# A change to a kernel

A Trainium2 kernel in raw Bass. Each change is traced through the code before it is run; then its result is given, and at the end why.

## The inputs

From the reference program:

~~~python
D_MODEL = 2048
BATCH = 1
SEQ = 256
DEPTH = 2
A_WIDTH = D_MODEL // 2
B_WIDTH = D_MODEL - A_WIDTH
A_GROUPS = 8
A_GROUP_DIM = A_WIDTH // A_GROUPS
CHUNK = 128
CONV_WIDTH = 3
ATTN_HEAD_DIM = 128
ATTN_HEADS = D_MODEL // ATTN_HEAD_DIM
DILATED_BRANCHES = ((128, 1), (512, 4), (2048, 16))
ATTN_BLOCK = 128
ROPE_THETA = 10000.0
FFN_DIM = 4 * D_MODEL
N_EVEN = (DEPTH + 1) // 2
N_ODD = DEPTH // 2
RMS_EPS = 1e-6
LN_EPS = 1e-5
ROPE_DIM = 64
Q_BLOCK = 128
NORM_EPS = 1e-6
NEG_INF = -1e30
DA_HEADS = 4
DA_QK_DIM = 64
DA_V_DIM = 128
DA_WIDTH = DA_HEADS * DA_V_DIM
DA_SUBLN_EPS = 1e-5
SW_HEADS = 16
SW_KV_HEADS = 2
SW_HEAD_DIM = 64
SW_WINDOW = 128
SW_WIDTH = SW_HEADS * SW_HEAD_DIM
SW_KV_WIDTH = SW_KV_HEADS * SW_HEAD_DIM
MLA_HEADS = 4
MLA_NOPE_DIM = 128
MLA_ROPE_DIM = 64
MLA_V_DIM = 128
MLA_Q_RANK = 512
MLA_KV_RANK = 512
MLA_WIDTH = MLA_HEADS * MLA_V_DIM
D_MIX = DA_WIDTH + SW_WIDTH + MLA_WIDTH
D_IN = 5952
_drawn_inputs = setup_inputs
def setup_inputs(seed=0):
    out = dict(first_inputs(seed))
    for name, value in second_inputs(seed + 1).items():
        if name != "x":
            out[name + "_2"] = value
    return out
def setup_inputs(seed=0):
    import zlib
    import numpy as np
    out = dict(_drawn_inputs(seed))
    spreads = {}
    factors = {'pre_norm_w_2': 3.189,
     'post_norm_w_2': 4.845,
     'diff_lambda_q1_2': 3.382,
     'diff_lambda_k1_2': 3.653,
     'diff_lambda_q2_2': 8.0,
     'diff_lambda_k2_2': 4.761,
     'diff_subln_w_2': 8.0,
     'sink_logits_2': 7.836,
     'mla_q_norm_w_2': 8.0,
     'mla_kv_norm_w_2': 8.0}
    for name, (base, spread) in spreads.items():
        noise = np.random.default_rng([zlib.crc32(name.encode()), seed]).standard_normal(out[name].shape)
        drawn = base * np.exp(spread * noise) if base else spread * noise
        out[name] = jnp.asarray(drawn.astype(out[name].dtype))
    for name, factor in factors.items():
        out[name] = (out[name] * factor).astype(out[name].dtype)
    return out
~~~

## The kernel

This version passes the check below. Parts that the changes do not touch are left out, as marked.

~~~python
import math
import numpy as np
import concourse.bass as bass
from concourse import mybir
from contextlib import ExitStack
F32 = mybir.dt.float32
F32R = mybir.dt.float32r
I32 = mybir.dt.int32
ACT = mybir.ActivationFunctionType
ALU = mybir.AluOpType
AXIS_X = mybir.AxisListType.X
P = 128
TOKENS = 256
TB = TOKENS // P
D = 2048
KB = D // P
UNITS = 16
LAYERS = 2
A_BLOCKS = 8
HEADS = 16
FFN_QUARTERS = 4
DA_HEADS, SW_BLOCKS, MLA_HEADS = 4, 8, 4
N_MIX0 = 5 * A_BLOCKS
N_OUT = KB
N_MLP = FFN_QUARTERS * 2 * KB
N_QKV = 3 * HEADS
N_DA = 4 * DA_HEADS
N_KV = 4
N_SW = 2 * SW_BLOCKS
N_LATENT = 8
N_MLA = 2 * MLA_HEADS
N_LAYER2 = N_DA + N_KV + N_SW + N_LATENT + N_MLA + N_OUT
C_MIX0 = 0
C_OUT0 = C_MIX0 + N_MIX0
C_MLP0 = C_OUT0 + N_OUT
C_QKV = C_MLP0 + N_MLP
C_OUT1 = C_QKV + N_QKV
C_MLP1 = C_OUT1 + N_OUT
# ... lines 39 to 44 stand in the diff
LN_EPS = 1e-5
SUBLN_EPS = 1e-5
MASKED = -1e30
NORM_GROUPS = [(0, 1), (1, 1)] + [(b, 2) for b in range(2, KB, 2)]
STAT_AT, SPREAD_AT = 0, 6
LATE = 4
LATENT = 4
COLS = 3 * P
NORMS = 6
G_PRE = 0
G_POST = G_PRE + NORMS * KB
CONV = G_POST + NORMS * KB
Q_NORM = CONV + 3 * A_BLOCKS
KV_NORM = Q_NORM + LAYERS * LATENT
SUBLN = KV_NORM + LAYERS * LATENT
SINK = SUBLN + LAYERS
INV_FREQ = SINK + LAYERS * 16
SIGN = INV_FREQ + 1
LAM_INIT = SIGN + 1
N_COLS = LAM_INIT + 2 * LAYERS
def squares_pre(n):
    return 2 * KB * n
def squares_post(n):
    return 2 * KB * n + KB
def build(nc, stream, x_t, columns, lambdas, w_spatial, b_spatial, positions, tables, out):
    ctx = ExitStack()
    with ctx:
        def sb(name, shape, dt=F32):
            return ctx.enter_context(nc.sbuf_tensor(name, shape, dt))
        sems = {}
        def sem(name):
            if name not in sems:
                sems[name] = ctx.enter_context(nc.semaphore(name))
            return sems[name]
        with nc.sbuf_tensor("raw", [P, 4, UNITS * P], F32) as raw:
            pass
        w_low = sb("w_low", [P, 4, UNITS * P], F32R)
        w_high = sb("w_high", [P, 4, UNITS * P], F32R)
        xs = sb("xs", [P, KB, 2, TOKENS], F32R)
        with nc.sbuf_tensor("x_squares", [P, KB, TOKENS], F32) as x_squares:
            pass
        inner = sb("inner", [P, KB, 2, TOKENS], F32R)
# ... lines 87 to 89 left out
        with nc.sbuf_tensor("latent", [P, 2 * LATENT, 2, TOKENS], F32R) as latent:
# ... lines 91 to 150 left out
        acc = [psum_bank(f"acc{i}") for i in range(4)]
        score = [psum_bank(f"score{i}") for i in range(2)]
        head_out = psum_bank("head_out")
        extra = psum_bank("extra")
        landed = [sem(f"landed_{s}") for s in range(4)]
        high_ready, low_ready = sem("high_ready"), sem("low_ready")
        product_done, summed = sem("product_done"), sem("summed")
        def dyn(t, i):
            return t[:, i] if isinstance(i, int) else t[:, bass.ds(i, 1)].rearrange("p a b -> p (a b)")
        def dyn2(t, i, part):
            if isinstance(i, int):
                return t[:, i, part]
            return t[:, bass.ds(i, 1), part].rearrange("p a b -> p (a b)")
        def dyn_col(t, i):
            return t[:, i:i + 1] if isinstance(i, int) else t[:, bass.ds(i, 1)]
        def column(i):
            return dyn_col(col, i)
        def latent_gain(l, i):
            return column((Q_NORM if i < LATENT else KV_NORM - LATENT) + i + LATENT * l)
        def at(value):
            return max(value, 0) if isinstance(value, int) else value
        block = ctx.enter_context(nc.Block())
        @block.sync
        def _(sp):
            def load(c, s):
                sp.dma_start(raw[:, s, :], stream[c] if isinstance(c, int)
                             else stream[bass.ds(c, 1)].rearrange("a p n -> (a p) n")).then_inc(landed[s], 16)
            sp.dma_start(col[:, :], columns).then_inc(sem("columns_landed"), 16)
            half = UNITS * P // 2
            for part in range(4):
                b = part * KB // 4
                sp.dma_start(h[:, b:b + KB // 4, :], x_t[:, b:b + KB // 4, :]).then_inc(sem(f"x_landed_{part}"), 16)
                if part == 0:
                    sp.dma_start(raw[:, 0, 0:half], stream[0, :, 0:half]).then_inc(sem("first_landed"), 16)
                if part == 1:
                    sp.dma_start(raw[:, 0, half:], stream[0, :, half:]).then_inc(landed[0], 16)
            for s in range(1, 4):
                load(s, s)
            sp.dma_start(consts[:, :], tables).then_inc(sem("tables_landed"), 16)
            sp.dma_start(spatial, w_spatial).then_inc(sem("spatial_landed"), 16)
# ... lines 191 to 215 stand in the diff
                sp.wait_ge(sem("h_ready"), KB * (NORMS - 1) + b + KB // 4)
                sp.dma_start(out[:, b:b + KB // 4, :], h[:, b:b + KB // 4, :]).then_inc(sem("out_written"), 16)
            sp.wait_ge(sem("out_written"), 4 * 16)
        @block.tensor
        def _(pe):
            def high_unit(s, kt, x):
                nc.tensor.matmul(acc[s][:, :], w_high[:, s, kt * P:(kt + 1) * P], x[:, kt, :, :],
                                 start=(kt == first_of[0]), stop=False, skip_group_check=True)
            first_of = [0]
# ... lines 225 to 254 stand in the diff
                pe.wait_ge(summed, c - 3)
                for kt in range(KB):
                    for part in range(2):
                        nc.tensor.matmul(whole, w_high[:, s, kt * P:(kt + 1) * P], x[:, kt, part, :],
                                         start=(kt == 0 and part == 0), stop=False)
                pe.wait_ge(low_ready, c + 1)
                for kt in range(KB):
                    mm = nc.tensor.matmul(whole, w_low[:, s, kt * P:(kt + 1) * P], x[:, kt, 0, :],
                                          start=False, stop=(kt == KB - 1))
                mm.then_inc(product_done, 1)
                pe.wait_ge(sem("square_added"), squares_post(m) + KB - 1)
                column_sums(sum_sq[:, :], True, False)
            def product_first(c, n):
                pe.wait_ge(high_ready, c + 3)
                pe.wait_ge(low_ready, c + 3)
                pe.wait_ge(summed, c - 1)
                pe.wait_ge(sem("xs_high"), KB * n + 1)
                for s in range(3):
                    nc.tensor.matmul(acc[s][:, 0:TOKENS], w_high[:, s, 0:P], xs[:, 0, 0, :], start=True, stop=False,
                                     skip_group_check=True)
                    low_unit(s, 0, xs, False)
                pe.wait_ge(sem("xs_ready"), KB * n + 1)
                for s in range(3):
                    nc.tensor.matmul(acc[s][:, TOKENS:], w_high[:, s, 0:P], xs[:, 0, 1, :], start=False, stop=False,
                                     skip_group_check=True)
                first_of[0] = None
                for kt in range(1, KB):
                    pe.wait_ge(sem("xs_ready"), KB * n + kt + 1)
                    for s in range(3):
                        high_unit(s, kt, xs)
                        mm = low_unit(s, kt, xs, kt == KB - 1)
                        if kt == KB - 1:
                            mm.then_inc(product_done, 1)
            def product_early(c, split0, late, order=None, hooks=None):
                order = order or list(range(KB))
                early = KB - late
                first_of[0] = order[0]
                for s in range(3):
                    pe.wait_ge(high_ready, c + s + 1)
                    pe.wait_ge(summed, c + s - 3)
                    for i, kt in enumerate(order[:early]):
                        if hooks and early * s + i in hooks:
                            hooks[early * s + i]()
                        if s == 0:
                            pe.wait_ge(sem("inner_ready"), split0 + i + 1)
                        high_unit(s, kt, inner)
                for s in range(3):
                    pe.wait_ge(low_ready, c + s + 1)
                    for kt in order[:early]:
                        low_unit(s, kt, inner, False)
                    for i, kt in enumerate(order[early:]):
                        if s == 0:
                            pe.wait_ge(sem("inner_ready"), split0 + early + i + 1)
                        high_unit(s, kt, inner)
                    for kt in order[early:]:
                        mm = low_unit(s, kt, inner, kt == order[-1])
                    mm.then_inc(product_done, 1)
            def column_sums(part, first, last):
                for n in range(TB):
                    mm = nc.tensor.matmul(extra[:, TOKENS + n:TOKENS + n + 1], part[:, n * P:(n + 1) * P],
                                          ones[:, 0:1], start=(first and n == 0), stop=last, skip_group_check=True)
                return mm
            def sum_over_features(part, done):
                column_sums(part, True, True).then_inc(sem(done), 1)
            def spread(r):
                pe.wait_ge(sem("root_ready"), r + 1)
                for n in range(TB):
                    mm = nc.tensor.matmul(extra[:, n * P:(n + 1) * P], root_of[:, n:n + 1].to_broadcast([P, P]), ident,
                                          start=True, stop=True, skip_group_check=True)
                mm.then_inc(sem("spread_done"), 1)
            def stat_pre(n, copied):
                pe.wait_ge(sem("scale_ready"), at(copied))
                pe.wait_ge(sem("square_added"), squares_pre(n) + KB)
                sum_over_features(sum_sq[:, :], "stat_done")
            def stat_post(m, r):
                pe.wait_ge(sem("squared"), squares_post(m) + KB)
                column_sums(sq[:, 1, :], False, True).then_inc(sem("square_added"), 1)
                spread(r)
            def scores(u, bank, pairs, q_ready):
                q_ready()
                pe.wait_ge(sem("prob_t_ready"), at(u - 1))
                for (lo, hi, t0) in ((0, P, 0), (P, COLS, P)):
                    for i, (q, k) in enumerate(pairs):
                        mm = nc.tensor.matmul(score[bank][:, lo:hi], q[:, t0:t0 + P], k[:, 0:hi - lo],
                                              start=(i == 0), stop=(i == len(pairs) - 1))
                mm.then_inc(sem("scores_done"), 1)
            def turn_prob(u, bank, count=1):
                pe.wait_ge(sem("prob_ready"), u + count)
                for lo, to in ((0, 0), (P, P), (2 * P, 2 * P)):
                    mm = nc.tensor.transpose(score[bank][:, to:to + P], prob[:, bank, lo:lo + P], ident)
                mm.then_inc(sem("prob_turned"), count)
            def turn_value(v, o):
                pe.wait_ge(sem("v_scaled"), v + 1)
                pe.wait_ge(sem("out_read"), at(o))
                for n in range(TB):
                    mm = nc.tensor.transpose(head_out[:, TOKENS + n * P:TOKENS + (n + 1) * P],
                                             v_t[:, n * P:(n + 1) * P], ident)
                mm.then_inc(sem("v_turned"), 1)
            def weigh(u, bank, values, o, v=None, part=(0, P), count=1, last=True):
                pe.wait_ge(sem("prob_t_ready"), u + count)
                if v is not None:
                    pe.wait_ge(sem("v_ready"), v + 1)
                pe.wait_ge(sem("out_read"), at(o))
                a, b = part
                nc.tensor.matmul(head_out[a:b, 0:TOKENS], values[:, 0, a:b], prob_t[:, bank, 0:TOKENS],
                                 start=True, stop=False, skip_group_check=True)
                mm = nc.tensor.matmul(head_out[a:b, P:TOKENS], values[:, 1, a:b], prob_t[:, bank, TOKENS:COLS],
# ... lines 362 to 370 stand in the diff
                product(c0 + 3, 3, inner)
                with pe.Fori(1, KB // 4 - 1) as i:
                    for s in range(4):
                        product(c0 + 4 * i + s, s, inner)
                last_products(c0 + KB - 4, m)
            def mlp_section(c0, split0, n, r, m):
                def quarter(q, first, last):
                    c = c0 + 2 * KB * q
                    if first:
                        product_first(c, n)
                        product(c + 3, 3, xs, hooks={STAT_AT: lambda: stat_pre(n, n), SPREAD_AT: lambda: spread(r)})
                    with pe.Fori(int(first), KB // 4) as i:
                        for s in range(4):
                            product(c + 4 * i + s, s, xs)
                    c = c + KB
                    product_early(c, split0 + KB * q, LATE)
                    product(c + 3, 3, inner)
                    with pe.Fori(1, KB // 4 - int(last)) as i:
                        for s in range(4):
                            product(c + 4 * i + s, s, inner)
                    if last:
                        last_products(c + KB - 4, m)
                quarter(0, True, False)
                with pe.Fori(1, FFN_QUARTERS - 1) as q:
                    quarter(q, False, False)
                quarter(FFN_QUARTERS - 1, False, True)
            pe.wait_ge(sem("first_high"), 1)
            for part in range(2):
                if part:
                    pe.wait_ge(high_ready, 1)
                for kt in range(part * KB // 2, (part + 1) * KB // 2):
                    pe.wait_ge(sem("xs_ready"), kt + 1)
                    high_unit(0, kt, xs)
                pe.wait_ge(low_ready if part else sem("first_low"), 1)
                for kt in range(part * KB // 2, (part + 1) * KB // 2):
                    mm = low_unit(0, kt, xs, kt == KB - 1)
            mm.then_inc(product_done, 1)
            def stat_of_input():
                pe.wait_ge(sem("tables_landed"), 16)
# ... lines 410 to 412 left out
            product(1, 1, xs)
            product(2, 2, xs, hooks={12: stat_of_input})
            def turn_av(j):
                pe.wait_ge(sem("av_gelu"), j + 1)
                pe.wait_ge(sem("av_copied"), at(j))
                for n in range(TB):
                    mm = nc.tensor.transpose(head_out[:, n * P:(n + 1) * P], (q_t, k_t)[j % 2][:, n * P:(n + 1) * P],
                                             ident)
                mm.then_inc(sem("av_turned"), 1)
            product(3, 3, xs, hooks={2: lambda: spread(0), 14: lambda: turn_av(0)})
            product(4, 0, xs, hooks={4: lambda: turn_av(1), 14: lambda: turn_av(2)})
            for j in range(5, A_BLOCKS):
                product(j, j % 4, xs, hooks={14: lambda: turn_av(j - 2)})
            def mix(j):
                pe.wait_ge(sem("av_staged"), j + 1)
                pe.wait_ge(sem("mix_read"), at(j))
                for n in range(TB):
                    mm = nc.tensor.matmul(head_out[:, n * P:(n + 1) * P], v_nat[:, n, :], dyn(spatial, j),
                                          start=True, stop=True, skip_group_check=True)
                mm.then_inc(sem("mix_done"), 1)
            def gating(j, first):
                c = A_BLOCKS + 4 * j
                product(c, 0, xs, hooks={12: lambda: turn_av(A_BLOCKS - 2)} if first else None)
# ... lines 436 to 438 left out
                product(c + 1, 1, xs)
                product(c + 2, 2, xs)
                product(c + 3, 3, xs, hooks={12: lambda: mix(j)})
            gating(0, True)
            with pe.Fori(1, A_BLOCKS) as j:
                gating(j, False)
            out_section(C_OUT0, 0, 2, 0, order=[b for j in range(A_BLOCKS) for b in (A_BLOCKS + j, j)])
            stat_post(0, 1)
            mlp_section(C_MLP0, 16, 1, 2, 1)
            stat_post(1, 3)
            def dilated_scores(hd, bank):
                def ready():
                    pe.wait_ge(sem("rotated"), 2 * hd + 2)
                scores(hd, bank, [(q_t, k_t)], ready)
            def dilated(i, first):
                for g in range(4):
# ... lines 455 to 457 left out
                    if lone:
                        product_first(c, 2)
                        product(c + 3, 3, xs, hooks={STAT_AT: lambda: stat_pre(2, 2), SPREAD_AT: lambda: spread(4)})
                        continue
                    second = first and g == 1
                    if not second:
                        product(c, s, xs)
                        turn_value(hd - 1, hd - 1)
                        turn_prob(hd - 1, (g - 1) % 2)
                    product(c + 1, (s + 1) % 4, xs, hooks={8: lambda: dilated_scores(0, 0)} if second else None)
# ... lines 468 to 472 left out
                    product(c + 2, (s + 2) % 4, xs, hooks={8: turns} if second else None)
# ... lines 474 to 477 left out
            with pe.Fori(1, HEADS // 4) as i:
# ... lines 479 to 482 left out
            out_section(C_OUT1, 80, 1, 2, hooks={
                20: last_dilated_turns, 34: lambda: weigh(HEADS - 1, 1, v_nat, HEADS - 1, v=HEADS - 1)})
            stat_post(2, 5)
            mlp_section(C_MLP1, 96, 3, 6, 3)
            for l in range(LAYERS):
                c0, u0, o0, v0, r0 = C_LAYER2 + N_LAYER2 * l, 16 + 28 * l, 16 + 16 * l, 16 + 9 * l, 8 + 8 * l
                rot0 = 32 + 22 * l
                stat_post(3 + l, r0 - 1)
                def diff_scores(hd):
                    def ready():
                        pe.wait_ge(sem("rotated"), rot0 + 2 * hd + 2)
                    for j in range(2):
                        a = j * (P // 2)
                        scores(u0 + 2 * hd + j, j, [(q_t[a:a + P // 2, :], k_t[a:a + P // 2, :])], ready)
# ... lines 497 to 505 left out
                def differential(hd):
                    c = c0 + 4 * hd
                    product(c, 0, xs)
                    diff_turns(hd - 1)
                    product(c + 1, 1, xs)
                    diff_weigh(hd - 1)
                    product(c + 2, 2, xs)
                    diff_scores(hd)
                    diff_stat(hd - 1)
                    product(c + 3, 3, xs)
                    spread(r0 + hd)
                product_first(c0, 4 + l)
                product(c0 + 3, 3, xs, hooks={STAT_AT: lambda: stat_pre(4 + l, 4 + 7 * l), SPREAD_AT: lambda: spread(r0)})
                product(c0 + 4, 0, xs, hooks={8: lambda: diff_scores(0)})
                product(c0 + 5, 1, xs, hooks={12: lambda: diff_turns(0)})
                product(c0 + 6, 2, xs)
# ... lines 522 to 524 left out
                product(c0 + 7, 3, xs)
                spread(r0 + 1)
                with pe.Fori(2, DA_HEADS) as hd:
                    differential(hd)
                c, hd = c0 + N_DA, DA_HEADS - 1
                product(c, 0, xs)
                diff_turns(hd)
                product(c + 1, 1, xs)
                diff_weigh(hd)
                product(c + 2, 2, xs)
# ... lines 535 to 537 left out
                product(c + 3, 3, xs, units=1)
# ... lines 539 to 545 left out
                def window(i, first):
                    for g in range(2):
                        b, c = 2 * i + g, c0 + N_DA + N_KV + 4 * i + 2 * g
                        lone = first and g == 0
                        product(c, 2 * g, xs, hooks={15: lambda: spread(r0 + DA_HEADS)} if lone else None)
                        product(c + 1, 2 * g + 1, xs, hooks=None if lone else {14: lambda: window_turns(b - 1)})
                        if not lone:
                            window_weigh(b - 1)
                        def ready():
                            pe.wait_ge(sem("rotated"), rot0 + 11 + b)
                        for j in range(2):
                            a = j * (P // 2)
                            scores(u0 + 8 + 2 * b + j, j, [(q_t[a:a + P // 2, :], kw_t[a:a + P // 2, :])], ready)
                window(0, True)
                with pe.Fori(1, SW_BLOCKS // 2) as i:
                    window(i, False)
                def latent_stat(i):
                    pe.wait_ge(sem("latent_squared"), 2 * LATENT * l + i + 1)
                    pe.wait_ge(sem("scale_ready"), 9 + 7 * l + i // LATENT)
                    for n in range(TB):
                        mm = nc.tensor.matmul(extra[:, TOKENS + n:TOKENS + n + 1], latent_sq[:, i % 2, n * P:(n + 1) * P],
                                              ones[:, 0:1], start=(i % LATENT == 0 and n == 0),
                                              stop=(i % LATENT == LATENT - 1), skip_group_check=True)
                    mm.then_inc(sem("latent_counted"), 1)
                c = c0 + N_DA + N_KV + N_SW
                for i in range(N_LATENT):
                    hooks = {1: {14: lambda: window_turns(SW_BLOCKS - 1)}, LATENT + 2: {4: lambda: spread(r0 + 5)}}
                    product(c + i, i % 4, xs, hooks=hooks.get(i))
# ... lines 574 to 579 left out
                def latent_products(c, s, hd):
                    s2 = (s + 2) % 4
                    where = [acc[s][:, 0:TOKENS], acc[s][:, TOKENS:], acc[s2][:, 0:TOKENS], acc[s2][:, TOKENS:]]
                    base = [0, LATENT, LATENT, 0]
                    pe.wait_ge(high_ready, c + 1)
                    pe.wait_ge(summed, c - 1 + int(hd == 0))
                    pe.wait_ge(sem("latent_ready"), 2 * LATENT * (l + 1))
                    for m in range(4):
                        for kt in range(LATENT):
                            w = w_high[:, s, (LATENT * m + kt) * P:(LATENT * m + kt + 1) * P]
                            for part in range(2):
                                nc.tensor.matmul(where[m], w, latent[:, base[m] + kt, part, :],
                                                 start=(m % 2 == 0 and kt == 0 and part == 0), stop=False,
                                                 skip_group_check=True)
                    pe.wait_ge(low_ready, c + 1)
                    for m in range(4):
                        for kt in range(LATENT):
                            w = w_low[:, s, (LATENT * m + kt) * P:(LATENT * m + kt + 1) * P]
                            mm = nc.tensor.matmul(where[m], w, latent[:, base[m] + kt, 0, :], start=False,
                                                  stop=(kt == LATENT - 1), skip_group_check=True)
                    mm.then_inc(product_done, 1)
                def mla_turns(hd):
                    turn_value(v0 + 5 + hd, o0 + 12 + hd)
                    turn_prob(u0 + 24 + hd, hd % 2)
                def mla_weigh(hd):
                    weigh(u0 + 24 + hd, hd % 2, v_nat, o0 + 12 + hd, v=v0 + 5 + hd)
                def mla_scores(hd):
                    a = (hd % 2) * (P // 2)
                    def ready():
                        pe.wait_ge(sem("rotated"), rot0 + 19 + hd)
                        pe.wait_ge(sem("nope_ready"), MLA_HEADS * l + hd + 1)
                    scores(u0 + 24 + hd, hd % 2, [(q_t, k_t), (qr_t[a:a + P // 2, :], kr_t[a:a + P // 2, :])], ready)
                c = c + N_LATENT
                for hd in range(MLA_HEADS):
                    hooks = {15: lambda: mla_scores(hd - 1)} if hd else {
                        4: lambda: latent_stat(N_LATENT - 2), 12: lambda: latent_stat(N_LATENT - 1)}
                    if hd > 1:
                        hooks[9] = lambda: mla_weigh(hd - 2)
                    product(c + 2 * hd, (2 * hd) % 4, xs, hooks=hooks)
                    if hd == 0:
                        spread(r0 + 6)
                    latent_products(c + 2 * hd + 1, (2 * hd + 1) % 4, hd)
                    if hd:
                        mla_turns(hd - 1)
                hd = MLA_HEADS - 1
                out_section(c + N_MLA, 160 + KB * l, 2, 4 + l, hooks={
                    9: lambda: mla_weigh(hd - 1), 14: lambda: mla_scores(hd), 34: lambda: mla_turns(hd),
                    41: lambda: mla_weigh(hd)})
            stat_post(NORMS - 1, 23)
        @block.scalar
        def _(act):
            def high(c, s, units=UNITS):
                act.wait_ge(landed[s], (c - s) * 4 + 16)
                nc.scalar.activation(w_high[:, s, 0:units * P], raw[:, s, 0:units * P], ACT.Copy)\
                    .then_inc(high_ready, 1)
            def ahead(c, s, units=UNITS):
                high(c + AHEAD, (s + AHEAD) % 4, units)
            def square(src, k, s, ready):
                ready()
                act.wait_ge(sem("square_added"), at(k - 1))
                nc.scalar.activation(sq[:, s % 2, :], src, ACT.Square).then_inc(sem("squared"), 1)
            def input_high(n, b):
                nc.scalar.activation(xs[:, b, 0, :], h[:, b, :], ACT.Copy,
                                     scale=column(G_PRE + KB * n + b)).then_inc(sem("xs_high"), 1)
            def norm_input(n, c):
                for b in range(KB):
                    act.wait_ge(sem("h_ready"), KB * (n - 1) + b + 1)
                    input_high(n, b)
                    square(h[:, b, :], squares_pre(n) + b, b, lambda: None)
                high(c + 3, 3)
            def gain(m, b):
                act.wait_ge(sem("squared"), squares_post(m) + b + 1)
                nc.scalar.activation(dyn(branch, b), dyn(branch, b), ACT.Copy, scale=column(G_POST + KB * m + b))\
                    .then_inc(sem("gained"), 1)
            def out_section(c0, m, more=True):
                def one(i, s):
                    c = c0 + 4 * i + s
                    if more or not isinstance(i, int) or not s:
                        ahead(c, s)
                    square(dyn(branch, 4 * i + s), squares_post(m) + 4 * i + s, s,
                           lambda: act.wait_ge(summed, c + 1))
                    gain(m, 4 * i + s)
                def last(b, s):
                    if more:
                        ahead(c0 + b, s)
                    square(acc[s][:, 0:TOKENS], squares_post(m) + b, s,
                           lambda: act.wait_ge(product_done, c0 + b + 1))
                    nc.scalar.activation(branch[:, b, :], acc[s][:, 0:TOKENS], ACT.Copy,
                                         scale=column(G_POST + KB * m + b)).then_inc(sem("gained"), 1)
                with act.Fori(0, KB // 4 - 1) as i:
                    for s in range(4):
                        one(i, s)
                for s in range(3):
                    one(KB // 4 - 1, s)
                last(KB - 1, 3)
            def split_high(src, b, s):
                act.wait_ge(sem("source_ready"), src + 1)
                nc.scalar.activation(dyn2(inner, b, 0), source[:, s, :], ACT.Copy).then_inc(sem("inner_high"), 1)
            def mlp_section(c0, src0, m, after_first=None):
                def quarter(q, first, last):
# ... lines 680 to 688 left out
                    with act.Fori(int(first), KB // 4) as i:
                        up_four(i, False)
                    def one(i, s):
# ... lines 692 to 694 left out
                        if last:
                            square(dyn(branch, b), squares_post(m) + b, s,
                                   lambda: act.wait_ge(sem("down_added"), 3 * KB * (m // 2) + 2 * KB + b + 1))
                            if isinstance(b, int) and b == KB - 2:
                                ahead(c + 1, s + 1)
                            gain(m, b)
                    with act.Fori(0, KB // 4 - int(last)) as i:
# ... lines 702 to 712 left out
                with act.Fori(1, FFN_QUARTERS - 1) as q:
                    quarter(q, False, False)
                quarter(FFN_QUARTERS - 1, False, True)
            def swap(rot, c, s, half):
                act.wait_ge(summed, c + 1)
# ... lines 718 to 724 left out
            def exp_scores(u, bank, sink=None):
                act.wait_ge(sem("negmax_ready"), u + 1)
                for t, (lo, hi) in enumerate(((0, P), (P, COLS))):
# ... lines 728 to 743 left out
            half = UNITS * P // 2
            for b in range(KB):
# ... lines 746 to 748 left out
                if b == 3:
                    act.wait_ge(sem("first_landed"), 16)
                    nc.scalar.activation(w_high[:, 0, 0:half], raw[:, 0, 0:half], ACT.Copy).then_inc(sem("first_high"), 1)
                if b == 7:
                    act.wait_ge(landed[0], 16)
                    nc.scalar.activation(w_high[:, 0, half:], raw[:, 0, half:], ACT.Copy).then_inc(high_ready, 1)
# ... lines 755 to 794 left out
            with act.Fori(1, A_BLOCKS) as j:
                gating(j, False)
            out_section(C_OUT0, 0)
            norm_input(1, C_MLP0)
# ... lines 799 to 804 left out
            mlp_section(C_MLP0, 16, 1, tables_and_lambdas)
            norm_input(2, C_QKV)
            def head_high(hd):
                act.wait_ge(sem("head_done"), hd + 1)
                nc.scalar.activation(dyn2(inner, hd, 0), head_out[:, 0:TOKENS], ACT.Copy)\
# ... lines 810 to 828 left out
            with act.Fori(1, HEADS // 4) as i:
# ... lines 830 to 833 left out
            out_section(C_OUT1, 2)
            norm_input(3, C_MLP1)
            mlp_section(C_MLP1, 80, 3)
            for l in range(LAYERS):
                c0, u0, o0, v0 = C_LAYER2 + N_LAYER2 * l, 16 + 28 * l, 16 + 16 * l, 16 + 9 * l
# ... lines 839 to 868 left out
                with act.Fori(1, DA_HEADS) as hd:
                    differential(hd, False)
                c, hd = c0 + N_DA, DA_HEADS - 1
                ahead(c, 0, units=1)
# ... lines 873 to 885 left out
                def window(i, first):
                    for g in range(2):
                        b, c = 2 * i + g, c0 + N_DA + N_KV + 4 * i + 2 * g
# ... lines 889 to 900 left out
                with act.Fori(1, SW_BLOCKS // 2) as i:
                    window(i, False)
                c = c0 + N_DA + N_KV + N_SW
                for i in range(N_LATENT):
# ... lines 905 to 907 left out
                    act.wait_ge(sem("latent_scaled"), N_LATENT * l + i + 1)
                    nc.scalar.activation(latent[:, i, 0, :], scaled[:, i % 2, :], ACT.Copy,
                                         scale=latent_gain(l, i)).then_inc(sem("latent_high"), 1)
                    if i > 1:
                        act.wait_ge(sem("latent_counted"), N_LATENT * l + i - 1)
# ... lines 913 to 916 left out
                c = c + N_LATENT
                for hd in range(MLA_HEADS):
# ... lines 919 to 925 left out
                    act.wait_ge(product_done, c + 2 * hd + 2)
                    act.wait_ge(sem("rot_sin"), rot0 + 18 + hd)
                    exchange(acc[(s + 3) % 4][:, TOKENS:], 32)
# ... lines 929 to 937 left out
                out_section(c + N_MLA, 4 + l, l < LAYERS - 1)
        @block.gpsimd
        def _(pool):
# ... lines 941 to 971 left out
            for l in range(LAYERS):
# ... lines 973 to 980 left out
        def _(dve):
            V = nc.vector
            def low(c, s, units=UNITS):
                dve.wait_ge(high_ready, c + 1)
                V.tensor_tensor(w_low[:, s, 0:units * P], raw[:, s, 0:units * P], w_high[:, s, 0:units * P],
                                ALU.subtract).then_inc(low_ready, 1)
            def ahead(c, s, units=UNITS):
                low(c + AHEAD, (s + AHEAD) % 4, units)
            def sum_halves(c, s, to=None):
                dve.wait_ge(product_done, c + 1)
                V.tensor_reduce(y[:, s % 2, :] if to is None else to, acc[s][:, :].rearrange("p (a t) -> p t a", a=2),
                                AXIS_X, ALU.add)\
                    .then_inc(summed, 1)
            def scale_by(to, c, s, scale, done):
                dve.wait_ge(summed, c + 1)
# ... lines 996 to 1010 left out
            def norm(m, n, r, c):
# ... lines 1012 to 1014 left out
                for i, (b, width) in enumerate(NORM_GROUPS):
# ... lines 1016 to 1028 left out
                if c is not None:
                    dve.wait_ge(summed, c - 1)
                    V.tensor_copy(unused, acc[3][:, 0:TB]).then_inc(summed, 1)
# ... lines 1032 to 1038 left out
            def split_low(split, b, s):
                dve.wait_ge(sem("inner_high"), split + 1)
                V.tensor_tensor(dyn2(inner, b, 1), source[:, s, :], dyn2(inner, b, 0), ALU.subtract)\
                    .then_inc(sem("inner_ready"), 1)
            def out_section(c0, more=True):
                def one(i, s):
                    c = c0 + 4 * i + s
                    sum_halves(c, s, dyn(branch, 4 * i + s))
                    if more or not isinstance(i, int) or not s:
                        ahead(c, s)
                with dve.Fori(0, KB // 4 - 1) as i:
# ... lines 1050 to 1055 left out
            def mlp_section(c0, split0, up0):
                def quarter(q, first, last):
# ... lines 1058 to 1073 left out
                    with dve.Fori(int(first), KB // 4) as i:
                        up_four(i, False)
                    def one(i, s):
# ... lines 1077 to 1080 left out
                        else:
                            sum_halves(c, s)
                            dve.wait_ge(summed, c + 1)
# ... lines 1084 to 1086 left out
                    with dve.Fori(0, KB // 4 - int(last)) as i:
                        for s in range(4):
                            one(i, s)
                    if last:
# ... lines 1091 to 1094 left out
                        dve.wait_ge(product_done, c + 1)
                        V.tensor_tensor(branch[:, KB - 1, :], branch[:, KB - 1, :], acc[3][:, 0:TOKENS], ALU.add)\
                            .then_inc(sem("down_added"), 1)
                quarter(0, True, False)
                with dve.Fori(1, FFN_QUARTERS - 1) as q:
                    quarter(q, False, False)
                quarter(FFN_QUARTERS - 1, False, True)
            def rotate_cos(c, s, table):
                dve.wait_ge(summed, c + 1)
# ... lines 1104 to 1111 left out
            def mask_max(u, bank, mask, scale, neg_sink=None):
# ... lines 1113 to 1117 left out
                for t, (lo, hi) in enumerate(((0, P), (P, COLS))):
# ... lines 1119 to 1124 left out
            def normalise(u, bank, sink=None):
# ... lines 1126 to 1132 left out
                for t, (lo, hi) in enumerate(((0, P), (P, COLS))):
# ... lines 1134 to 1136 left out
            half = UNITS * P // 2
            for b in range(KB):
                xs_low(0, b)
                if b == 3:
                    dve.wait_ge(sem("first_high"), 1)
                    V.tensor_tensor(w_low[:, 0, 0:half], raw[:, 0, 0:half], w_high[:, 0, 0:half], ALU.subtract)\
                        .then_inc(sem("first_low"), 1)
                if b == 7:
                    dve.wait_ge(high_ready, 1)
                    V.tensor_tensor(w_low[:, 0, half:], raw[:, 0, half:], w_high[:, 0, half:], ALU.subtract)\
                        .then_inc(low_ready, 1)
            low(1, 1)
            low(2, 2)
            for part, to in enumerate((sum_sq, turned)):
# ... lines 1151 to 1226 left out
            with dve.Fori(1, A_BLOCKS) as j:
# ... lines 1228 to 1242 left out
            for i, (turn, shift) in enumerate(((0.25, math.pi / 2), (0.0, 0.0))):
# ... lines 1244 to 1255 left out
            products = tanh_g[:, :].rearrange("p (l i f) -> p l i f", l=LAYERS, i=2)
# ... lines 1257 to 1260 left out
            V.tensor_scalar(neg_sinks, col[:, SINK:SINK + 16 * LAYERS], -1.0, None, ALU.mult).then_inc(sem("sinks_ready"), 1)
            V.tensor_tensor(subln_gain, col[:, SUBLN:SUBLN + LAYERS], col[:, LAM_INIT + LAYERS:LAM_INIT + 2 * LAYERS],
                            ALU.mult).then_inc(sem("gains_ready"), 1)
            out_section(C_OUT0)
            norm(0, 1, 1, C_MLP0)
            norm_scale(2, 1, 1)
            mlp_section(C_MLP0, 16, 0)
# ... lines 1268 to 1270 left out
            link(V.tensor_tensor(lam, lam_exp[:, 0:2 * LAYERS:2], lam_exp[:, 1:2 * LAYERS:2], ALU.subtract))
            link(V.tensor_tensor(lam, lam, col[:, LAM_INIT:LAM_INIT + LAYERS], ALU.add))
# ... lines 1273 to 1306 left out
            def head_low_out(hd):
# ... lines 1308 to 1310 left out
                V.tensor_tensor(dyn2(inner, hd, 1), source[:, 0, :], dyn2(inner, hd, 0), ALU.subtract)\
                    .then_inc(sem("inner_ready"), 1)
            dilated(0, True)
            with dve.Fori(1, HEADS // 4) as i:
                dilated(i, False)
            head_low_out(HEADS - 1)
            out_section(C_OUT1)
            norm(2, 3, 5, C_MLP1)
            norm_scale(6, 3, 3)
            mlp_section(C_MLP1, 96, 64)
            for l in range(LAYERS):
                c0, u0, o0, v0, r0 = C_LAYER2 + N_LAYER2 * l, 16 + 28 * l, 16 + 16 * l, 16 + 9 * l, 8 + 8 * l
# ... lines 1323 to 1327 left out
                def gate_in(c, s, g):
                    if not isinstance(g, int) or g:
# ... lines 1330 to 1352 left out
                def combine(hd):
# ... lines 1354 to 1359 left out
                    for t, (lo, hi) in enumerate(((0, P), (P, COLS))):
# ... lines 1361 to 1363 left out
                    for t, (lo, hi) in enumerate(((0, P), (P, COLS))):
# ... lines 1365 to 1400 left out
                with dve.Fori(1, DA_HEADS) as hd:
                    differential(hd, False)
                c, hd = c0 + N_DA, DA_HEADS - 1
# ... lines 1404 to 1407 left out
                ahead(c, 0, units=1)
# ... lines 1409 to 1423 left out
                def window(i, first):
                    for g in range(2):
                        b, c = 2 * i + g, c0 + N_DA + N_KV + 4 * i + 2 * g
# ... lines 1427 to 1447 left out
                with dve.Fori(1, SW_BLOCKS // 2) as i:
                    window(i, False)
                c = c0 + N_DA + N_KV + N_SW
                for i in range(N_LATENT):
                    sum_halves(c + i, i % 4)
                    if i > 1:
                        dve.wait_ge(sem("latent_squared"), N_LATENT * l + i - 1)
# ... lines 1455 to 1460 left out
                    dve.wait_ge(sem("latent_high"), N_LATENT * l + i + 1)
                    dve.wait_ge(sem("latent_scaled"), N_LATENT * l + i + 1)
# ... lines 1463 to 1467 left out
                    if i == LATENT:
                        mean(r0 + 5, LATENT * P, NORM_EPS, "latent_counted", N_LATENT * l + LATENT)
# ... lines 1470 to 1475 left out
                c = c + N_LATENT
                mean(r0 + 6, LATENT * P, NORM_EPS, "latent_counted", N_LATENT * (l + 1))
                for hd in range(MLA_HEADS):
# ... lines 1479 to 1495 left out
                    dve.wait_ge(product_done, c_u + 1)
                    dve.wait_ge(sem("swapped_ready"), rot0 + 19 + hd)
                    dve.wait_ge(sem("scores_done"), u0 + 24 + hd)
                    V.tensor_tensor(q_t[:, :], acc[s + 1][:, 0:TOKENS], scale_lat[:, 0, :], ALU.mult)
                    V.tensor_tensor(k_t[:, :], acc[s + 1][:, TOKENS:], scale_lat[:, 1, :], ALU.mult)\
# ... lines 1501 to 1503 left out
                    V.tensor_tensor(v_t[:, :], acc[s3][:, 0:TOKENS], scale_lat[:, 1, :], ALU.mult)\
                        .then_inc(sem("v_scaled"), 1)
                    V.tensor_tensor(scaled[:, 0, :], acc[s3][:, TOKENS:], rope_q[:, 0, :], ALU.mult).then_inc(summed, 1)
                    dve.wait_ge(summed, c_u + 1)
# ... lines 1508 to 1516 left out
                out_section(c + N_MLA, l < LAYERS - 1)
            norm(NORMS - 1, None, 23, None)
def weight_stream(w_in_ab, w_out_ab, w_qkv, w_o, w_up, w_down, w_in_2, w_uq_2, w_ukv_2, w_out_2):
    stream = np.zeros((LOADED, P, UNITS, P), np.float32)
    at = [0]
    def put(columns):
        stream[at[0]] = columns.reshape(UNITS, P, P).transpose(1, 0, 2)
# ... lines 1524 to 1534 left out
    def mlp(layer):
        for q in range(FFN_QUARTERS):
# ... lines 1537 to 1539 left out
    for hd in range(HEADS):
# ... lines 1541 to 1545 left out
    for layer in range(LAYERS):
        w = w_in_2[layer]
        for hd in range(DA_HEADS):
# ... lines 1549 to 1561 left out
        for hd in range(MLA_HEADS):
# ... lines 1563 to 1573 left out
    return stream.reshape(LOADED, P, UNITS * P)
def per_feature(sink_logits_2, gains_pre, gains_post, conv_w, q_norm, kv_norm, subln):
    col = np.zeros((P, N_COLS), np.float32)
    for i, g in enumerate(gains_pre):
        col[:, G_PRE + KB * i:G_PRE + KB * (i + 1)] = g.reshape(KB, P).T
    for i, g in enumerate(gains_post):
        col[:, G_POST + KB * i:G_POST + KB * (i + 1)] = g.reshape(KB, P).T
    col[:, CONV:CONV + 3 * A_BLOCKS] = conv_w[0].reshape(3 * A_BLOCKS, P).T
    col[:, Q_NORM:Q_NORM + LAYERS * LATENT] = q_norm.reshape(LAYERS * LATENT, P).T
    col[:, KV_NORM:KV_NORM + LAYERS * LATENT] = kv_norm.reshape(LAYERS * LATENT, P).T
    col[:, SUBLN:SUBLN + LAYERS] = subln.T
    col[:, SINK:SINK + 16 * LAYERS] = sink_logits_2.reshape(1, -1)
# ... lines 1586 to 1588 left out
    for layer in range(LAYERS):
        lam_init = 0.8 - 0.6 * math.exp(-0.3 * layer)
        col[:, LAM_INIT + layer] = lam_init
        col[:, LAM_INIT + LAYERS + layer] = 1 - lam_init
# ... lines 1593 to 1608 left out
def kernel(x, norm_mix_pre, norm_mix_post, norm_mlp_pre, norm_mlp_post, w_in_ab, w_spatial, b_spatial,
# ... lines 1610 to 1617 left out
    arrays = {
# ... lines 1619 to 1622 left out
        "lambdas": np.ascontiguousarray(np.broadcast_to(lambdas.reshape(1, LAYERS, 256), (P, LAYERS, 256))),
# ... lines 1624 to 1629 left out
    args = [nc.dram_tensor(name, a.shape, mybir.dt.from_np(a.dtype), kind="ExternalInput").ap()
            for name, a in arrays.items()]
# ... lines 1632 to 1635 left out
~~~

## The check

Each version is built for the chip and then run in the instruction-level simulator with its race detector on. The run must end, and the outputs must be finite and agree with the reference within bounds. A version can fail by a data race, a semaphore race, a deadlock, NaN or inf, wrong values, a read of memory that it has not written, or a refusal by the build. The simulator fills memory that was never written with NaN and refuses most reads of bytes that still belong to an earlier tile. The race detector takes semaphore waits and drains, with what follows from them, as order. Queue order serves between TensorE's matmuls and transposes, except in the row-tile case below; on another engine it does not order a compute instruction's write after an earlier compute instruction's read, whatever the distance. It also counts as data races, when nothing orders them, two engines on one PSUM bank and 32-partition quadrant, reads included; two matmuls from different row tiles of one tiling mode into one bank and quadrant; and two Pool instructions in which different Q7 cores both read or both write the same 16 partitions, the cores being counted from each operand's start partition. A wait on an engine's compute instruction covers its earlier compute instructions. Most reads of SBUF or PSUM bytes last written under another tensor's name are refused, padding included.

## Change 1, to the kernel above

~~~diff
--- before.py
+++ after.py
@@ -39,6 +39,12 @@
 C_LAYER2 = C_MLP1 + N_MLP
 CHUNKS = C_LAYER2 + LAYERS * N_LAYER2
 SECTIONS = (C_MLP0, C_QKV, C_MLP1, C_LAYER2, C_LAYER2 + N_LAYER2)
+LATENT_CHUNKS = [C_LAYER2 + N_LAYER2 * l + N_DA + N_KV + N_SW + N_LATENT + 2 * hd + 1
+                 for l in range(LAYERS) for hd in range(MLA_HEADS)]
+OUT_CHUNKS = [C_OUT0, C_OUT1] + [C_LAYER2 + N_LAYER2 * (l + 1) - N_OUT for l in range(LAYERS)]
+DOWN_CHUNKS = [c + 2 * KB * q + KB for c in (C_MLP0, C_MLP1) for q in range(FFN_QUARTERS)]
+LOW_LAST = ({0} | {c + s for c in SECTIONS + tuple(OUT_CHUNKS + DOWN_CHUNKS) for s in range(3)} | set(LATENT_CHUNKS)
+            | {c - 1 for c in SECTIONS} | {CHUNKS - 1})
 AHEAD = 3
 LOADED = CHUNKS + AHEAD
 NORM_EPS = 1e-6
@@ -191,25 +197,13 @@
             sp.dma_start(bias_s, b_spatial).then_inc(sem("bias_landed"), 16)
             sp.dma_start(gate[:, :].bitcast(I32), positions).then_inc(sem("positions_landed"), 16)
             sp.dma_start(lam_vectors, lambdas).then_inc(sem("lambdas_landed"), 16)
-            group = 1
-            for m, c in enumerate(SECTIONS):
-                with sp.Fori(group, c // 4) as i:
-                    for s in range(4):
-                        sp.wait_ge(product_done, 4 * i + (s - 3))
-                        load(4 * i + s, s)
-                for s in range(4):
-                    if s == 2:
-                        sp.wait_ge(sem("low_passed"), m + 1)
-                    else:
-                        sp.wait_ge(product_done, c + s - 3)
-                    load(c + s, s)
-                group = c // 4 + 1
-            with sp.Fori(group, LOADED // 4) as i:
-                for s in range(4):
-                    sp.wait_ge(product_done, 4 * i + (s - 3))
-                    load(4 * i + s, s)
-            for c in range(LOADED - LOADED % 4, LOADED):
-                sp.wait_ge(product_done, c - 3)
+            passed = 0
+            for c in range(4, LOADED):
+                if c - 4 in LOW_LAST:
+                    sp.wait_ge(product_done, c - 3)
+                else:
+                    passed += 1
+                    sp.wait_ge(sem("low_passed"), passed)
                 load(c, c % 4)
             for part in range(4):
                 b = part * KB // 4
@@ -225,30 +219,24 @@
             def low_unit(s, kt, x, stop, start=False):
                 return nc.tensor.matmul(acc[s][:, TOKENS:], w_low[:, s, kt * P:(kt + 1) * P], x[:, kt, 0, :],
                                         start=start, stop=stop, skip_group_check=True)
-            def product(c, s, x, units=UNITS, ready=None, hooks=None):
-                pe.wait_ge(high_ready, c + 1)
+            def product(c, s, x, units=UNITS, hooks=None):
+                hooks = {in_order(kt): hook for kt, hook in (hooks or {}).items()}
+                pe.wait_ge(low_ready, c + 1)
                 pe.wait_ge(summed, at(c - 3))
-                first_of[0] = 0
-                for kt in range(units):
-                    if hooks and kt in hooks:
-                        hooks[kt]()
-                    if ready:
-                        ready(kt)
-                    high_unit(s, kt, x)
-                pe.wait_ge(low_ready, c + 1)
-                for kt in range(units):
-                    mm = low_unit(s, kt, x, kt == units - 1)
+                for i in range(2 * units):
+                    if i in hooks:
+                        hooks[i]()
+                    kt = i % units
+                    if i < units:
+                        mm = low_unit(s, kt, x, False, start=(kt == 0))
+                        if kt == units - 1:
+                            mm.then_inc(sem("low_passed"), 1)
+                    else:
+                        mm = nc.tensor.matmul(acc[s][:, :], w_high[:, s, kt * P:(kt + 1) * P], x[:, kt, :, :],
+                                              start=False, stop=(kt == units - 1), skip_group_check=True)
                 mm.then_inc(product_done, 1)
-            def product_low_first(c, s, x):
-                pe.wait_ge(low_ready, c + 1)
-                pe.wait_ge(summed, c - 3)
-                for kt in range(KB):
-                    mm = low_unit(s, kt, x, False, start=(kt == 0))
-                mm.then_inc(sem("low_passed"), 1)
-                for kt in range(KB):
-                    mm = nc.tensor.matmul(acc[s][:, :], w_high[:, s, kt * P:(kt + 1) * P], x[:, kt, :, :],
-                                          start=False, stop=(kt == KB - 1), skip_group_check=True)
-                mm.then_inc(product_done, 1)
+            def in_order(kt):
+                return 2 * kt if kt <= KB // 2 else KB // 2 + kt
             def product_last(c, s, x, m):
                 whole = acc[s][:, 0:TOKENS]
                 pe.wait_ge(high_ready, c + 1)
@@ -362,9 +350,8 @@
                                       start=False, stop=True, skip_group_check=True)
                 mm.then_inc(sem("head_done"), 1)
             def last_products(c, m):
-                for s in range(2):
+                for s in range(3):
                     product(c + s, s, inner)
-                product_low_first(c + 2, 2, inner)
                 product_last(c + 3, 3, inner, m)
             def out_section(c0, split0, late, m, order=None, hooks=None):
                 product_early(c0, split0, late, order, hooks)
~~~

### Trace

1. The hunks, in order.
 - Constants: adds `LATENT_CHUNKS`, `OUT_CHUNKS`, `DOWN_CHUNKS`, `LOW_LAST`.
 - Sync loads: the loops become one unrolled loop over c = 4..LOADED-1. It waits on `product_done` when c-4 is in `LOW_LAST`, otherwise on the running count of `low_passed`. It touches `raw` and `landed[s]`.
 - `product`: low units run first, `low_passed` is incremented after them, and high units follow. The `high_ready` wait goes and hook positions are remapped. It touches `acc[s]`, `w_low`, `w_high`. `product_low_first` is removed.
 - `last_products`: three plain products, then `product_last`.

2. Do the chunk numbers agree with the counts? C_OUT0 = 40, C_MLP0 = 56, and its first down half starts at 56+16 = 72. `DOWN_CHUNKS` gives 72, 104, 136, 168 for that section. `product_early` handles 72, 73, 74, and `LOW_LAST` holds those three. The section starts (`product_first`) and their predecessors (`product_last`) are in the set, as are the eight latent chunks and chunk 0. Every other printed chunk goes through `product`, which increments `low_passed` once, also with `units=1`, where kt == 0 == units-1. The count agrees with the k-th ordinary chunk.

3. Does the new accumulation order lose partial sums? The low unit at kt = 0 has `start=True` on `acc[s][:, TOKENS:]`. The Trainium skill's PSUM page states that such a matmul clears the written bits over the whole bank for its quadrants. The first high unit then covers columns 0..511 with `start=False`. Columns 0..255 have clear bits and are overwritten; columns 256..511 are set and accumulate. Later units add to both halves. The sums are the intended ones.

4. Is dropping `high_ready` in `product` safe for reading `w_high`? DVE `low` has `dve.wait_ge(high_ready, c + 1)` before it increments `low_ready`. `pe.wait_ge(low_ready, c + 1)` therefore carries ACT's write of `w_high[s]` too.

5. Is `raw[:, s]` free when the load is issued on `low_passed`? Its readers are ACT `high(c)` and DVE `low(c)`. Both precede `low_ready` c+1, hence the low units and `low_passed`. Load c+4 cannot overwrite `raw` under a reader. ACT's wait on `landed[s]` for c also precedes this, so two loads never share that semaphore in flight.

6. Do the hooks stay reachable? `in_order` maps 2→4, 4→8, 8→16, 9→17, 12→20, 14→22, 15→23, with no collision and all below 32. A hook in product c now sits behind `low_ready` c+1. A cycle would need DVE to issue `low(c)` after waiting on that hook's result. The deciding DVE lines around chunk 3 (1151 to 1226) are left out, so no finding rests on this.

7. What protects `w_high[:, s]` from being overwritten? Its writer is `act.wait_ge(landed[s], (c - s) * 4 + 16)` followed by the `activation` into `w_high[:, s, ...]`. The function has no wait on PE. Before the change `landed` for chunk c implied the load, which implied `product_done` of c-4 for the ordinary chunks, so all high units of c-4 had ended. After the change it implies only that the low units of c-4 have ended, and the high units, which read `w_high[:, s]`, come after them. Protection now needs some other ACT wait that covers product c-4 before `high(c)`.

8. Does the output section have such a wait? In `one`, `ahead(c, s)` calls `high(c + 3)`, whose slot was last used by product c-1. The preceding `one` executed `act.wait_ge(summed, c)` through `square`, and `summed` for c-1 follows `product_done`. With c0 = 40, c = 44: `high(47)` comes after `summed` ≥ 44, so product 43 has finished. This place closes for inner trips. The first trip depends on gating lines that are left out.

9. Do the latent projections have one? The printed wait `latent_scaled` for i follows DVE's `sum_halves(c + i)`, so when ACT reaches the next chunk, product c+i is finished. That holds inside this loop too.

10. Do the MLP down halves have one? ACT's `one(i, s)` has three lines left out, then `if last:` with the `down_added` wait, `square` and `gain`. Only the last quarter prints a wait on a product result. In quarters 0, 1 and 2 DVE writes the down results into `branch`, and ACT has no printed consumer of them. Its work there is the look-ahead conversion, fenced by `landed`.
 By hand for quarter 0:
 - PE: `product_early` does 72, 73, 74, then `product(75, 3, inner)` issues 16 low units, increments `low_passed`, then issues 16 high units reading `w_high[:, 3]`.
 - Sync: c = 79, c-4 = 75 is not in `LOW_LAST`. The wait is on `low_passed`, so the load into slot 3 may begin while those 16 high units are ahead.
 - ACT: `ahead(75, 2)` is `high(78, 2)`, whose load waited `product_done` ≥ 75, which covers chunk 74 only. `ahead(76, 0)` is `high(79, 3)`. It waits `landed[3]` ≥ (79-3)*4+16 = 320, which follows from `low_passed` alone. It then writes `w_high[:, 3]`.
 The high units of 75 read the same bytes, and no printed wait orders them before that write. A middle trip, 76 with `high(80, 0)`, is the same.

11. Might the three unprinted lines hold a wait? They stand where b, c and the `ahead` call must be. The last quarter treats b == KB-2 apart: it calls `ahead(c + 1, s + 1)` only after the `down_added` wait for b. That call converts slot 2, the one slot whose load was already on `low_passed` before the change. So that case was ordered by hand, while the other calls could lean on `landed`. The printed evidence goes against a wait there.

12. Is the other writer, DVE `low(c+4)` into `w_low[:, s]`, safe? It follows `high_ready` of c+4, which follows `landed` and `low_passed` of chunk c. All low units of c have ended, so `w_low` is covered. Only `w_high` loses its fence.

13. Weighing. The bank arithmetic, `raw` reuse and counts hold. A hook deadlock is possible only through unseen lines. The access met first is ACT's `w_high` write in the non-last down halves against PE's high units of the product four chunks earlier, starting with chunk 79 against 75. A detector that between engines takes only waits and drains, with what follows from them, as order should report it whatever the timing. The forecast is a data race.

Verdict before the run: it fails with a data race (chance of passing: 12 in 100).

### Result

The version failed with a data race.

~~~text
RaceCondition: Single-core race (core 0)
WRITE(w_high) without proper synchronization with prior op READ(w_high) which is PE instruction #327, but this WRITE is only synchronized with PE instructions through #326.
Prior Instruction I-1484 :  PE Matmult out=[dt.float32@acc1_set:[[512, 128], [1, 512]]] in=[dt.float32r@xs_set:[[8192, 128], [1, 512]], dt.float32r@w_high_set+2048:[[8192, 128], [1, 128]]] start_tensor_calc=False stop_tensor_calc=False tile_size=(128, 128) tile_position=(0, 0) 
Current Instruction I-12106 : ACT Activation wait:S[landed_1]>=64 out=[dt.float32r@w_high_set+2048:[[8192, 128], [1, 2048]]] in=[dt.float32@raw_set+2048:[[8192, 128], [1, 2048]], 0, 1, 0] func=ActivationFunctionType.Copy  update:S[high_ready]++1
~~~

## Trying a fix

Step 7 found it. `landed_1>=64` is `high(13)`: (13 - 1) * 4 + 16. PE #327 is product 9's first high unit; #326, the last low unit, is all `low_passed` carries. This occurs in gating, before step 10's place, so `high` itself must wait for product c-4.

~~~diff
--- before.py
+++ after.py
@@ -617,4 +617,5 @@
         def _(act):
             def high(c, s, units=UNITS):
+                act.wait_ge(product_done, at(c - 3))
                 act.wait_ge(landed[s], (c - s) * 4 + 16)
                 nc.scalar.activation(w_high[:, s, 0:units * P], raw[:, s, 0:units * P], ACT.Copy)\
~~~

`product_done` >= c-3 means product c-4 has ended, high units included, and all printed conversions from chunk 1 on go through `high`. Chunks 1 to 3 wait for zero. The early loads stay on `low_passed`. The original loads already implied this wait, save slot 2 at section starts, where ACT has seen that product's result. The remaining risk is a hook now behind `low_ready`, which could deadlock through left-out DVE lines. Chance of passing: 82 in 100.

The patched version passed the check.

The pass confirms that the added wait orders the conversions and that no hook deadlocks in the simulator; the patched version was not run on a chip. The patch cures the fault. It keeps the low-first order and the early loads, and gives up only converting chunk c while product c-4's high units still run, which was the fault. The guess at left-out DVE lines concerned only the forecast's deadlock risk.

## Why change 1 failed

The rule comes from the check: between engines only waits and drains, with what follows from them, give order. In the kernel before the change, load 13 waited for `product_done` ≥ 4·3 + (1 - 3) = 10, so `landed` implied that product 9 had ended.

A chip has no such order either. The Trainium skill's overview calls unsynced concurrent access by independent engines a real hazard. Whether the load's duration usually hides it was not run.

The trace in hindsight. The forecast was right, and step 7 decided it.

Step 13 is false in "starting with chunk 79 against 75": the reported pair is chunk 13 against product 9.

Step 10 is false in "`ahead(75, 2)` is `high(78, 2)`": slot 2 follows from `ahead(75, 3)`, since (3 + 3) % 4 = 2. Its `high(79, 3)` and 320 recount correctly.

Step 2 is false in "Every other printed chunk goes through `product`": each output section begins with `product_early`, whose three chunks, 40 to 42 in the first, the step does not name. Its conclusion about the count holds, because `OUT_CHUNKS` puts them in `LOW_LAST`.

Steps 10 and 11 rested on three left-out ACT lines and an inference from the `KB - 2` case; the result does not test that pair, and the patched version's wait covers it. Step 9 relied on an unprinted `latent_scaled` increment. Step 8's doubt concerned the output section's first trip, `high(43)` against product 39; the fault appeared earlier, in gating.

Step 5 is false in "Its readers are ACT `high(c)` and DVE `low(c)`": the context of `raw` is closed before `w_low` of the same size is allocated, so `w_low` takes its bytes and the low units read them too. Its conclusion holds, because `low_passed` follows those low units. The patched version settles step 6: the hooks do not deadlock in the simulator.

To carry over. When a buffer's reload is released earlier, before the last readers of a second buffer derived from it, check what fenced the writer of that second buffer, because the load's completion may have been its only order after those readers.
